# A change to a kernel

A Trainium2 kernel in Tile. Each change is traced through the code before it is run; then its result is given, and at the end why.

## The inputs

From the reference program:

~~~python
D_MODEL = 1024
BATCH = 1
SEQ = 256
DEPTH = 1
ATTN_HEADS = 8
ATTN_WIDTH = D_MODEL // 2
ATTN_HEAD_DIM = ATTN_WIDTH // ATTN_HEADS
MLSTM_HEADS = 4
MLSTM_WIDTH = D_MODEL - ATTN_WIDTH
MLSTM_HEAD_DIM = MLSTM_WIDTH // MLSTM_HEADS
IN_COLS = 3 * ATTN_WIDTH + 2 * MLSTM_WIDTH
CONV_WIDTH = 4
MLSTM_CHUNK = 64
MOBA_BLOCK = 256
MOBA_TOPK = 3
MOBA_QCHUNK = 32
D_FF = ((8 * D_MODEL // 3 + 127) // 128) * 128
N_MOD = 9
EPS = 1e-6
kernel_name = 'hymba_moba_mlstm_macaron_adaln'
_first_inputs = setup_inputs
_narrow_inputs = setup_inputs
~~~

The reference program's inputs, by name, type and shape:

~~~text
x: float32 [1, 256, 1024]
c: float32 [1, 1024]
w_ada: float32 [1, 1024, 9216]
b_ada: float32 [1, 9216]
ffn1_norm: float32 [1, 1024]
ffn1_w_gate: float32 [1, 1024, 2816]
ffn1_w_up: float32 [1, 1024, 2816]
ffn1_w_down: float32 [1, 2816, 1024]
mix_norm: float32 [1, 1024]
w_in: float32 [1, 1024, 2560]
conv_w: float32 [1, 4, 512]
conv_b: float32 [1, 512]
w_q_m: float32 [1, 4, 128, 128]
w_k_m: float32 [1, 4, 128, 128]
w_v_m: float32 [1, 4, 128, 128]
w_if: float32 [1, 1536, 8]
b_if: float32 [1, 8]
mlstm_norm: float32 [1, 512]
mlstm_skip: float32 [1, 512]
attn_norm: float32 [1, 512]
w_out: float32 [1, 1024, 1024]
ffn2_norm: float32 [1, 1024]
ffn2_w_gate: float32 [1, 1024, 2816]
ffn2_w_up: float32 [1, 1024, 2816]
ffn2_w_down: float32 [1, 2816, 1024]
final_norm: float32 [1024]
~~~

## The kernel

This version passes the check below.

~~~python
from contextlib import ExitStack
import numpy as np
import concourse.bass as bass
import concourse.tile as tile
from concourse import mybir
from concourse._compat import with_exitstack
from concourse.masks import make_identity
F32 = mybir.dt.float32
F32R = mybir.dt.float32r
BF16 = mybir.dt.bfloat16
AF = mybir.ActivationFunctionType
ALU = mybir.AluOpType
AX = mybir.AxisListType
P = 128
T = 256
D = 1024
ND = 8
NF = 22
W = T + 2
NH = 4
AH = 8
EPS = 1e-6
NEG = -1e30
C_BADA = 0
C_N1 = 72
C_N2 = 80
C_N3 = 88
C_NF = 96
C_CW = 104
C_CB = 120
C_MN = 124
C_SK = 128
C_AN = 132
C_BIF = 136
NSM = 137
TC = {"schedule_with_timeline_sim": True}
class Ordered:
    def __init__(self, tc, eng):
        self.tc, self.eng, self.on = tc, eng, False
    def __getattr__(self, name):
        f = getattr(self.eng, name)
        def call(*a, **k):
            r = f(*a, **k)
            return self.tc.keep_in_program_order(r) if self.on else r
        return call
@with_exitstack
def layer(ctx: ExitStack, tc: tile.TileContext, i, out: bass.AP):
    nc = tc.nc
    act, dve, pool, pe = (Ordered(tc, e) for e in (nc.scalar, nc.vector, nc.gpsimd, nc.tensor))
    sp = nc.sync
    def ordered(on):
        for e in (act, dve, pool, pe):
            e.on = on
    ordered(True)
    cst = ctx.enter_context(tc.tile_pool(name="cst", bufs=1))
    wp = ctx.enter_context(tc.tile_pool(name="wp", bufs=1))
    tmp = ctx.enter_context(tc.tile_pool(name="tmp", bufs=3))
    psp = ctx.enter_context(tc.tile_pool(name="psp", bufs=1, space=bass.MemoryType.PSUM))
    cnt = [0]
    def nm(s):
        cnt[0] += 1
        return f"{s}_{cnt[0]}"
    BANKS = {"b": 2, "m": 2, "a": 4}
    def bank(tag):
        return psp.tile([P, 512], F32, tag=tag, name=nm("ps" + tag), bufs=BANKS[tag])
    def t256(tag="t", dt=F32, bufs=2):
        return tmp.tile([P, T], dt, tag=tag, name=nm(tag), bufs=bufs)
    def as32(ap):
        return ap.bitcast(F32)
    def const(shape, dt, name):
        return cst.tile(shape, dt, tag=name, name=name)
    def dma(out, in_):
        return tc.keep_in_program_order(sp.dma_start(out, in_))
    def tables(name):
        tc.keep_in_program_order(act.preload_act_table_set(name))
    c_row = wp.tile([1, D], F32, tag="ada", name="c_row", bufs=3)
    x_sb = const([P, ND, T], F32, "x")
    sm = const([P, NSM], F32, "sm")
    dma(c_row, i["c"])
    dma(x_sb[:, 0:4], i["x"][:, 0:4])
    dma(x_sb[:, 4:8], i["x"][:, 4:8])
    dma(sm, i["small"])
    ones_m = const([P, P], F32, "ones_m")
    dve.memset(ones_m, 1.0 / D)
    eps_t = const([P, 1], F32, "eps")
    dve.memset(eps_t, EPS)
    tables("natural_log_exp_and_others")
    zeros = wp.tile([P, 512], F32, tag="prod", name="zeros", bufs=1)
    dve.memset(zeros, 0.0)
    ones_r = const([P, P], F32R, "ones_r")
    dve.tensor_scalar(ones_r, ones_m, float(D), None, ALU.mult)
    c_hl = wp.tile([P, D], F32R, tag="whi", name="c_hl", bufs=5)
    for k in range(2):
        dve.tensor_copy(c_hl[:, k * 512:(k + 1) * 512], zeros)
    c_bc = const([P, D], F32, "c_bc")
    sq = wp.tile([P, 2048], F32, tag="raw", name="sq", bufs=4).rearrange("p (d t) -> p d t", t=T)
    pw = bank("a")
    def warm(n):
        for _ in range(n):
            pe.matmul(pw[:, 0:P], ones_m, ones_m, start=True, stop=True)
    warm(9)
    act.activation(c_hl[0:1], c_row, AF.Copy)
    dve.tensor_tensor(c_hl[32:33], c_row, as32(c_hl[0:1]), ALU.subtract)
    pc = [bank("m") for _ in range(2)]
    for k in range(2):
        pe.matmul(pc[k], ones_r, c_hl[:, k * 512:(k + 1) * 512], start=True, stop=True)
    warm(2)
    act.activation(c_bc[:, 0:512], pc[0], AF.Copy)
    dve.tensor_tensor(sq[:, 0:4], x_sb[:, 0:4], x_sb[:, 0:4], ALU.mult)
    dve.tensor_tensor(sq[:, 0:2], sq[:, 0:2], sq[:, 2:4], ALU.add)
    act.activation(sq[:, 4:8], x_sb[:, 4:8], AF.Square)
    act.activation(c_bc[:, 512:1024], pc[1], AF.Copy)
    dve.tensor_tensor(sq[:, 4:6], sq[:, 4:6], sq[:, 6:8], ALU.add)
    ident = const([P, P], F32, "ident")
    make_identity(nc, ident)
    ident_b = const([P, P], BF16, "ident_b")
    make_identity(nc, ident_b)
    maskq = const([P, P], BF16, "maskq")
    pool.memset(maskq, 0.0)
    pool.affine_select(out=maskq, in_=maskq, compare_op=ALU.is_ge, fill=NEG, base=0,
                       pattern=[[-1, P]], channel_multiplier=1)
    maskt = const([P, T], F32, "maskt")
    pool.memset(maskt, 0.0)
    pool.affine_select(out=maskt, in_=maskt, compare_op=ALU.is_ge, fill=NEG, base=0,
                       pattern=[[1, T]], channel_multiplier=-1)
    ohc = const([P, NH, NH], F32, "ohc")
    pool.memset(ohc, 0.0)
    for h in range(NH):
        pool.memset(ohc[:, h, h:h + 1], 1.0)
    oh32 = const([36, NH, P], F32, "oh32")
    pool.memset(oh32, 0.0)
    for base in (0, 32):
        pool.affine_select(out=oh32, in_=oh32, compare_op=ALU.not_equal, fill=1.0, base=base,
                           pattern=[[1, NH], [0, P]], channel_multiplier=-1)
    ohr = const([36, NH, P], F32R, "ohr")
    dve.tensor_copy(ohr, oh32)
    SP = 1024
    chunks = [i["gu1"][n] for n in range(NF)]
    chunks += [i["dn1"][n] for n in range(11)]
    chunks += [i["wxm"][n] for n in range(2)]
    chunks += [i["wqk"][0], i["wqk"][1], i["wv"][0], i["wqk"][2], i["wqk"][3], i["wv"][1]]
    chunks += [i["wz"][n] for n in range(2)] + [i["wout"][n] for n in range(4)]
    chunks += [i["guA2"][n] for n in range(4)]
    chunks += [i["guB2"][n] for n in range(NF - 3)]
    chunks += [i["dn2"][n] for n in range(11)]
    raws, parts, used = [], [], [0]
    def raw_tile():
        return wp.tile([P, 2048], F32, tag="raw", name=nm("raw"), bufs=4)
    def load_to(n):
        while len(raws) <= min(n, len(chunks) - 1):
            src = chunks[len(raws)]
            n1 = src.shape[-1]
            raw = raw_tile()[:, 0:n1]
            cuts = 1 if len(raws) > 3 else 2
            for k in range(cuts):
                sl = slice(k * n1 // cuts, (k + 1) * n1 // cuts)
                dma(raw[:, sl], src[:, sl])
            raws.append(raw)
    def split_piece():
        if not parts or len(parts[-1]) * SP >= raws[len(parts) - 1].shape[-1]:
            parts.append([])
        raw, w = raws[len(parts) - 1], parts[-1]
        b = len(w) * SP
        m = min(SP, raw.shape[-1] - b)
        hi = wp.tile([P, SP], F32R, tag="whi", name=nm("whi"), bufs=5)
        lo = wp.tile([P, SP], F32R, tag="wlo", name=nm("wlo"), bufs=5)
        src = raw[:, b:b + m]
        act.activation(hi[:, 0:m], src, AF.Copy)
        dve.tensor_tensor(lo[:, 0:m], src, as32(hi[:, 0:m]), ALU.subtract)
        w.append((hi, lo))
    def split_to(n):
        n = min(n, len(chunks) - 1)
        while len(parts) <= n or len(parts[n]) * SP < raws[n].shape[-1]:
            split_piece()
    def weights(ahead=3):
        n = used[0]
        used[0] += 1
        load_to(n + ahead)
        split_to(n + 1)
        return parts[n]
    def part(w, b0, n):
        hi, lo = w[b0 // SP]
        b0 %= SP
        return hi[:, b0:b0 + n], lo[:, b0:b0 + n]
    def mm3(ps, w, b0, xh, xl, start, stop):
        hi, lo = part(w, b0, P)
        pe.matmul(ps, hi, xh, start=start, stop=False, skip_group_check=True)
        pe.matmul(ps, lo, xh, start=False, stop=False, skip_group_check=True)
        pe.matmul(ps, hi, xl, start=False, stop=stop, skip_group_check=True)
    mod = const([P, 72], F32, "mod")
    b1 = const([P, 72], F32, "b1")
    dve.tensor_scalar(b1, sm[:, 0:72], 1.0, None, ALU.add)
    gs = [const([P, ND], F32, f"gs{k}") for k in range(3)]
    sh = [const([P, ND], F32, f"sh{k}") for k in range(3)]
    gt = [const([P, ND], F32, f"gt{k}") for k in range(3)]
    NCOL = [C_N1, C_N2, C_N3]
    def ada(col, on_pool=False):
        t = wp.tile([P, D], F32, tag="ada", name=nm("ada"), bufs=3)
        dma(t, i["ada"][col])
        junk = wp.tile([P, D], BF16, tag="junk", name=nm("junk"), bufs=1)
        dve.scalar_tensor_tensor(junk, t, 1.0, c_bc, ALU.mult, ALU.mult,
                                 accum_out=mod[:, col:col + 1])
    def ada_gate_fin(k):
        s0 = 24 * k + 16
        dve.tensor_tensor(gt[k], mod[:, s0:s0 + 8], b1[:, s0:s0 + 8], ALU.add)
        if k != 1:
            dve.tensor_scalar(gt[k], gt[k], 0.5, None, ALU.mult)
    def scale_fin(k, a=0, b=ND, eng=dve):
        s0 = 24 * k + 8
        if b - a == 1:
            eng.tensor_scalar(gs[k][:, a:b], mod[:, s0 + a:s0 + b], b1[:, s0 + a:s0 + b],
                              sm[:, NCOL[k] + a:NCOL[k] + b], ALU.add, ALU.mult)
            return
        t = tmp.tile([P, ND], F32, tag="fin", name=nm("fin"), bufs=2)
        dve.tensor_tensor(t[:, a:b], mod[:, s0 + a:s0 + b], b1[:, s0 + a:s0 + b], ALU.add)
        dve.tensor_tensor(gs[k][:, a:b], t[:, a:b], sm[:, NCOL[k] + a:NCOL[k] + b], ALU.mult)
    def shift_fin(k, a=0, b=ND, eng=dve):
        s0 = 24 * k
        eng.tensor_tensor(sh[k][:, a:b], mod[:, s0 + a:s0 + b], sm[:, s0 + a:s0 + b], ALU.add)
    def ada_jobs(col, fin):
        r = [lambda on, c=c: ada(col + c, on) for c in range(8)]
        last = r[7]
        r[7] = lambda on: (last(on), fin())
        return r
    def scale_jobs(k):
        return ada_jobs(24 * k + 8, lambda: scale_fin(k))
    def shift_jobs(k):
        return ada_jobs(24 * k, lambda: shift_fin(k))
    def gate_jobs(k):
        return ada_jobs(24 * k + 16, lambda: ada_gate_fin(k))
    def newton(r0, v, shape, tag, eps=EPS):
        q = tmp.tile(shape, F32, tag="nw" + tag, name=nm("nw"), bufs=1)
        dve.scalar_tensor_tensor(q, r0, -0.5, r0, ALU.mult, ALU.mult)
        dve.scalar_tensor_tensor(q, v, eps, q, ALU.add, ALU.mult)
        dve.scalar_tensor_tensor(r0, q, 1.5, r0, ALU.add, ALU.mult)
    def rstd_of(parts, ones=None, tag="m", pre=True, mid=None):
        ps = bank(tag)[:, 0:T]
        for n, s in enumerate(parts):
            pe.matmul(ps, ones_m if ones is None else ones, s, start=(n == 0), stop=(n == len(parts) - 1))
        r = t256("rr", bufs=2)
        l = t256("rl", bufs=1)
        if pre:
            tables("natural_log_exp_and_others")
        act.activation(l, ps, AF.Ln, bias=eps_t)
        act.activation(r, l, AF.Exp, scale=-0.5)
        if mid:
            mid()
        newton(r, ps, [P, T], "x")
        return r
    hh = const([P, ND, W], F32R, "hh")
    hl = const([P, ND, W], F32R, "hl")
    def norm_whole(k, d, r):
        t = const([P, T], F32, "h_whole")
        dve.scalar_tensor_tensor(t, x_sb[:, d], gs[k][:, d:d + 1], r, ALU.mult, ALU.mult)
        act.activation(t, t, AF.Identity, bias=sh[k][:, d:d + 1])
        return t
    def norm_h(k, d, r):
        t = t256("ht", bufs=3)
        dve.scalar_tensor_tensor(t, x_sb[:, d], gs[k][:, d:d + 1], r, ALU.mult, ALU.mult)
        act.activation(hh[:, d, 0:T], t, AF.Identity, bias=sh[k][:, d:d + 1])
        dve.scalar_tensor_tensor(hl[:, d, 0:T], t, sh[k][:, d:d + 1], as32(hh[:, d, 0:T]), ALU.add, ALU.subtract)
    def pre_h(k, d):
        act.activation(hh[:, d, 0:T], x_sb[:, d], AF.Copy, scale=gs[k][:, d:d + 1])
        dve.scalar_tensor_tensor(hl[:, d, 0:T], x_sb[:, d], gs[k][:, d:d + 1], as32(hh[:, d, 0:T]),
                                 ALU.mult, ALU.subtract)
    def pre_shift(k):
        for c in range(2):
            act.activation(hh[:, :, T + c], sh[k], AF.Copy)
            dve.tensor_tensor(hl[:, :, T + c], sh[k], as32(hh[:, :, T + c]), ALU.subtract)
    def hilo(hi, lo, src):
        act.activation(hi, src, AF.Copy)
        dve.tensor_tensor(lo, src, as32(hi), ALU.subtract)
    acc = const([P, T], F32, "acc")
    def add_sq(d, eng):
        s = t256("sq", bufs=3)
        act.activation(s, x_sb[:, d], AF.Square)
        if d == 0:
            eng.tensor_copy(acc, s)
        elif d < ND - 1:
            eng.tensor_tensor(acc, acc, s, ALU.add)
        return s
    def residual(d, ps, g, k):
        dve.scalar_tensor_tensor(x_sb[:, d], ps, g[:, d:d + 1], x_sb[:, d], ALU.mult, ALU.add)
        if k is None:
            s = add_sq(d, pool)
            pool.tensor_scalar(fin_u[0][:, d], x_sb[:, d], sm[:, C_NF + d:C_NF + d + 1], None, ALU.mult)
            return s
        if d == ND - 1:
            s = add_sq(d, pool)
            pre_h(k, d)
        else:
            pre_h(k, d)
            s = add_sq(d, pool)
        return s
    fin_u = [None]
    def finish(gh, gl, ft, g, u):
        s = t256("sl")
        act.activation(s, g, AF.Silu)
        m = t256("gm")
        dve.tensor_tensor(m, s, u, ALU.mult)
        hilo(gh[:, ft], gl[:, ft], m)
    def finish_pre(gh, gl, ft, g, u, r):
        c = tmp.tile([P, 1], F32, tag="col", name=nm("col"), bufs=3)
        act.activation(c, g[:, T:T + 1], AF.Copy)
        t = t256("ht", bufs=3)
        dve.tensor_tensor(t, r, g[:, 0:T], ALU.mult)
        s = t256("sl")
        act.activation(s, t, AF.Silu, bias=c)
        t2 = t256("ht", bufs=3)
        dve.tensor_tensor(t2, r, u[:, 0:T], ALU.mult)
        m = t256("gm")
        dve.scalar_tensor_tensor(m, t2, u[:, T:T + 1], s, ALU.add, ALU.mult)
        hilo(gh[:, ft], gl[:, ft], m)
    ring = ["b", "m", "a", "a", "b", "m", "a", "a"]
    def ffn(k, nxt):
        nfa = 3
        with tc.tile_pool(name=f"g{k}", bufs=1) as gp:
            g2 = gp.tile([P, NF, 2, T], F32R, name=f"g2{k}")
            gh, gl = g2[:, :, 0], g2[:, :, 1]
            if k == 0:
                half = gp.tile([P, 8, 2 * T], F32, name="half")
                def adas(d):
                    ada(d, d > 0)
                    ada(8 + d)
                def fins(d):
                    scale_fin(0, d, d + 1)
                    shift_fin(0, d, d + 1)
                    norm_h(0, d, r1)
                def first(w, ps, x):
                    for ft in range(8):
                        for g in range(2):
                            pe.matmul(ps[ft][:, g * T:(g + 1) * T], w[:, (ft * 2 + g) * P:(ft * 2 + g + 1) * P], x,
                                      start=(g == 0), stop=False, skip_group_check=True)
                def outer(w, ps, d, stop, done=None):
                    for ft in range(8):
                        for g in range(2):
                            mm3(ps[ft][:, g * T:(g + 1) * T], w, (ft * 2 + g) * P, hh[:, d, 0:T], hl[:, d, 0:T],
                                start=False, stop=stop)
                        if done:
                            done(ft)
                def inner(w, f2, pb, d0, stop):
                    for d in range(4):
                        for g in range(2):
                            mm3(pb[:, g * T:(g + 1) * T], w, ((f2 * 4 + d) * 2 + g) * P, hh[:, d0 + d, 0:T],
                                hl[:, d0 + d, 0:T], start=(d == 0 and g == 0), stop=(stop and d == 3))
                def keep(ft):
                    if ft % 2:
                        act.activation(half[:, ft], ps[ft], AF.Copy)
                    else:
                        dve.tensor_copy(half[:, ft], ps[ft])
                ps = [bank(t) for t in ring]
                r1 = rstd_of([sq[:, d] for d in (0, 1, 4, 5)], pre=False,
                             mid=lambda: (warm(16), ada(8), ada(0), load_to(0), scale_fin(0, 0, 1, pool),
                                         shift_fin(0, 0, 1, pool)))
                h0 = norm_whole(0, 0, r1)
                parts.append([raws[0][:, k * SP:(k + 1) * SP] for k in range(2)])
                used[0] += 1
                for d in range(4):
                    ordered(d == 0)
                    if d < 3:
                        adas(d + 1)
                        load_to(d + 1)
                        fins(d + 1)
                        split_to(d + 1)
                        w = parts[d]
                        used[0] += d > 0
                    else:
                        w = weights()
                    if d == 0:
                        first(raws[0], ps, h0)
                    else:
                        outer(w, ps, d, False, keep if d == 3 else None)
                    if d == 1:
                        hilo(hh[:, 0, 0:T], hl[:, 0, 0:T], h0)
                ps = [bank(t) for t in ring]
                for j in range(4):
                    w = weights()
                    adas(4 + j)
                    fins(4 + j)
                    for f2 in range(2):
                        inner(w, f2, ps[2 * j + f2], 0, False)
                for d in range(4, 8):
                    w = weights()
                    if d > 5:
                        side(1, 0)
                    outer(w, ps, d, d == 7)
                late = [lambda ft=ft, pb=pb: finish(gh, gl, 8 + ft, pb[:, 0:T], pb[:, T:2 * T])
                        for ft, pb in enumerate(ps)]
                for j in range(4):
                    late.pop(0)()
                    late.pop(0)()
                    w = weights()
                    side(1, 1)
                    for f2 in range(2):
                        ft = 2 * j + f2
                        pb = bank(ring[ft])
                        inner(w, f2, pb, 4, True)
                        o = half[:, ft]
                        dve.tensor_tensor(o, o, pb, ALU.add)
                        finish(gh, gl, ft, o[:, 0:T], o[:, T:2 * T])
                late = []
                nfa = 16
            else:
                ps = [bank(t) for t in ("b", "b", "a", "a", "a", "a")]
                for d in range(ND):
                    if d % 2 == 0:
                        w = weights()
                    for n in range(6):
                        mm3(ps[n][:, 0:W], w, (d % 2 * 6 + n) * P, hh[:, d], hl[:, d],
                            start=(d == 0), stop=(d == ND - 1))
                    if d == 3:
                        r = rstd_of([acc, nxt_sq[0]])
                late = [lambda ft=ft: finish_pre(gh, gl, ft, ps[2 * ft], ps[2 * ft + 1], r) for ft in range(3)]
            for ft in range(nfa, NF):
                if late:
                    late.pop(0)()
                w = weights()
                if late:
                    late.pop(0)()
                side(*QF[k])
                if k == 0:
                    pb = bank(ring[ft % 8])
                    for d in range(ND):
                        for g in range(2):
                            mm3(pb[:, g * T:(g + 1) * T], w, (d * 2 + g) * P, hh[:, d, 0:T], hl[:, d, 0:T],
                                start=(d == 0 and g == 0), stop=(d == ND - 1))
                    finish(gh, gl, ft, pb[:, 0:T], pb[:, T:2 * T])
                else:
                    pb = [bank("maba"[ft % 4 - 3]) for g in range(2)]
                    for g in range(2):
                        for d in range(ND):
                            mm3(pb[g][:, 0:W], w, (g * ND + d) * P, hh[:, d], hl[:, d],
                                start=(d == 0), stop=(d == ND - 1))
                    finish_pre(gh, gl, ft, pb[0], pb[1], r)
            tables("natural_log_exp_and_others")
            w, rest = None, []
            for d in range(ND):
                pd = bank(ring[d % 8])
                for ft in range(NF):
                    b = d * NF + ft
                    if b % 16 == 0:
                        w = weights()
                        side(*QD[k][b // 16 % 2])
                    hi, lo = part(w, (b % 16) * P, P)
                    pe.matmul(pd, hi, g2[:, ft], start=(ft == 0), stop=(ft == NF - 1), skip_group_check=True)
                    rest.append(lambda lo=lo, ft=ft, pd=pd: pe.matmul(
                        pd[:, 0:T], lo, gh[:, ft], start=False, stop=(ft == NF - 1), skip_group_check=True))
                    while rest and (ft < NF - 4 or ft == NF - 1):
                        rest.pop(0)()
                dve.scalar_tensor_tensor(x_sb[:, d], pd[:, T:2 * T], gt[k][:, d:d + 1], x_sb[:, d], ALU.mult, ALU.add)
                nxt_sq[0] = residual(d, pd[:, 0:T], gt[k], nxt)
                if d == 6 and nxt is not None:
                    pre_shift(nxt)
    nxt_sq = [None]
    QF, QD, jobs = ((1,), (), (0,)), (((1,), (1, 0)), ((), ()), ((), ())), []
    def side(*on):
        for o in on:
            if jobs:
                jobs.pop(0)(o)
    jobs += scale_jobs(1) + gate_jobs(0) + shift_jobs(1) + gate_jobs(1) + scale_jobs(2) + shift_jobs(2)
    ffn(0, 1)
    px = [bank("a") for _ in range(4)]
    for c in range(2):
        w = weights()
        side(1)
        for d4 in range(4):
            d = c * 4 + d4
            for h in range(NH):
                mm3(px[h][:, 0:W], w, d4 * 512 + h * P, hh[:, d], hl[:, d], start=(d == 0), stop=(d == 7))
            if d == 0:
                r = rstd_of([acc, nxt_sq[0]], pre=False)
    with tc.tile_pool(name="mix", bufs=1) as mp:
        mixer(tc, nc, i, mp, locals())
    with tc.tile_pool(name="fin", bufs=1) as fp:
        u = fin_u[0] = fp.tile([P, ND, T], F32, name="u_out")
        jobs += gate_jobs(2)
        ffn(2, None)
        r = rstd_of([acc, nxt_sq[0]], pre=False)
        r2 = r.unsqueeze(1).to_broadcast([P, 2, T])
        for d in range(0, ND, 2):
            dve.tensor_tensor(u[:, d:d + 2], u[:, d:d + 2], r2, ALU.mult)
            (sp, nc.scalar)[d // 2 % 2].dma_start(out[:, d:d + 2], u[:, d:d + 2])
def mixer(tc, nc, i, mp, L):
    act, dve, pool, pe, sp = L["act"], L["dve"], L["pool"], L["pe"], L["sp"]
    nm, bank, t256, as32, dma = L["nm"], L["bank"], L["t256"], L["as32"], L["dma"]
    weights, part, mm3, hilo = L["weights"], L["part"], L["mm3"], L["hilo"]
    sm, hh, hl, tmp, eps_t = L["sm"], L["hh"], L["hl"], L["tmp"], L["eps_t"]
    residual, newton, rstd_of, tables = L["residual"], L["newton"], L["rstd_of"], L["tables"]
    ident, ident_b, maskq, maskt, ohc, ohr = (L[k] for k in ("ident", "ident_b", "maskq", "maskt", "ohc", "ohr"))
    nxt_sq, r, px, acc2 = L["nxt_sq"], L["r"], L["px"], L["acc"]
    side, jobs = L["side"], L["jobs"]
    def mt(shape, name, dt=F32, tag=None, bufs=1):
        return mp.tile(shape, dt, name=nm(name), tag=tag or name, bufs=bufs)
    def tiles(*done):
        w = weights()
        for g in range(2):
            pb = bank("b")
            for d in range(8):
                mm3(pb[:, 0:W], w, (g * 8 + d) * P, hh[:, d], hl[:, d], start=(d == 0), stop=(d == 7))
            done[g](pb)
            yield
    def shifted(dst):
        def done(pb):
            col = tmp.tile([P, 1], F32, tag="col", name=nm("col"), bufs=3)
            act.activation(col, pb[:, T:T + 1], AF.Copy)
            t = t256("ht", bufs=3)
            dve.tensor_tensor(t, r, pb[:, 0:T], ALU.mult)
            act.activation(dst, t, AF.Identity, bias=col)
        return done
    ones_h = mt([P, P], "ones_h")
    pool.memset(ones_h, 2.0 / D)
    wTv = L["raw_tile"]()
    dma(wTv, i["wm"])
    wT = wTv[:, 0:1536].rearrange("p (n e) -> p n e", e=P)
    wv0 = wTv[:, 1536:2048].rearrange("p (n e) -> p n e", e=P)
    wif = tmp.tile([P, 12, 40], F32, tag="wif", name="wif", bufs=1)
    dma(wif, i["wif"])
    wfold = mt([P, 1344], "wfold", tag="cn")
    wg = wfold[:, 0:320].rearrange("p (n c) -> p n c", c=40)
    wqk = wfold[:, 320:832].rearrange("p (n c) -> p n c", c=P)
    wv = wfold[:, 832:1344].rearrange("p (n c) -> p n c", c=P)
    def fold():
        pg = bank("a")
        for h in range(NH):
            pe.matmul(pg[:, h * 40:(h + 1) * 40], wT[:, h], wif[:, h * 3], start=(h == 0), stop=False,
                      skip_group_check=True)
            pe.matmul(pg[:, h * 40:(h + 1) * 40], wT[:, 4 + h], wif[:, h * 3 + 1], start=False, stop=True,
                      skip_group_check=True)
            pe.matmul(pg[:, 160 + h * 40:160 + (h + 1) * 40], wT[:, 8 + h], wif[:, h * 3 + 2], start=False,
                      stop=True, skip_group_check=True)
        act.activation(wfold[:, 0:320], pg[:, 0:320], AF.Copy)
        pqk = bank("a")
        for h in range(NH):
            pe.matmul(pqk[:, h * P:(h + 1) * P], wT[:, h], wT[:, 4 + h], start=(h == 0), stop=(h == NH - 1),
                      skip_group_check=True)
        act.activation(wfold[:, 320:832], pqk, AF.Copy, scale=float(P) ** -0.5)
        vmean = mt([P, NH], "vmean")
        dve.tensor_reduce(vmean, wv0, AX.X, ALU.add)
        dve.tensor_scalar(vmean, vmean, 1.0 / P, None, ALU.mult)
        for h in range(NH):
            dve.tensor_scalar(wv[:, h], wv0[:, h], vmean[:, h:h + 1], None, ALU.subtract)
    xm = mt([P, NH, T + 3], "xm", tag="A")
    dve.memset(xm[:, :, 0:3], 0.0)
    xc = mt([P, NH, T], "xc")
    def conv(h):
        col = tmp.tile([P, 1], F32, tag="col", name=nm("col"), bufs=3)
        act.activation(col, px[h][:, T:T + 1], AF.Copy)
        t = t256("ht", bufs=3)
        dve.tensor_tensor(t, r, px[h][:, 0:T], ALU.mult)
        act.activation(xm[:, h, 3:T + 3], t, AF.Identity, bias=col)
        cv = t256("gm")
        cw = C_CW + h * 4
        pool.tensor_scalar(cv, xm[:, h, 0:T], sm[:, cw:cw + 1], sm[:, C_CB + h:C_CB + h + 1], ALU.mult, ALU.add)
        for k in range(1, 4):
            dve.scalar_tensor_tensor(cv, xm[:, h, k:k + T], sm[:, cw + k:cw + k + 1], cv, ALU.mult, ALU.add)
        act.activation(xc[:, h], cv, AF.Silu)
    vm = mt([P, 2, NH, P], "vm")
    def m_values():
        for s in range(2):
            pv = bank("m")
            for h in range(NH):
                pe.matmul(pv[:, h * P:(h + 1) * P], xm[:, h, 3 + s * P:3 + (s + 1) * P], wv[:, h],
                          start=(h == 0), stop=(h == NH - 1), skip_group_check=True)
            act.activation(vm[:, s], pv, AF.Copy)
    qk = mt([P, NH, T], "qk")
    def m_queries():
        for h2 in range(2):
            pq = bank("m")
            for h in (2 * h2, 2 * h2 + 1):
                pe.matmul(pq[:, h % 2 * T:(h % 2 + 1) * T], wqk[:, h], xc[:, h], start=(h % 2 == 0), stop=True,
                          skip_group_check=True)
            act.activation(qk[:, 2 * h2:2 * h2 + 2], pq, AF.Copy)
    rows = mt([36, T], "rows", F32R)
    dve.tensor_scalar(rows, maskt[0:36], 0.0, None, ALU.mult)
    def spread(src):
        act.activation(rows[0:4], src, AF.Copy)
        dve.tensor_tensor(rows[32:36], src, as32(rows[0:4]), ALU.subtract)
    st = {}
    lneps = mt([NH, 1], "lneps")
    pool.memset(lneps, float(np.log(EPS)))
    def gates():
        pgt = bank("m")
        for h in range(NH):
            pe.matmul(pgt[0:40, 0:T], wg[:, 4 + h], xm[:, h, 3:T + 3], start=(h == 0), stop=False,
                      skip_group_check=True)
            pe.matmul(pgt[0:40, 0:T], wg[:, h], xc[:, h], start=False, stop=(h == NH - 1), skip_group_check=True)
        bi, bf = sm[0:4, C_BIF:C_BIF + 1], sm[32:36, C_BIF:C_BIF + 1]
        ee = mt([NH, T], "ee", tag="R2")
        act.activation(ee, pgt[32:36, 0:T], AF.Abs, bias=bf)
        tables("natural_log_exp_and_others")
        act.activation(ee, ee, AF.Exp, scale=-1.0)
        gf = mt([NH, T], "gf", tag="R1")
        dve.tensor_scalar(gf, pgt[32:36, 0:T], bf, 0.0, ALU.add, ALU.min)
        lg = mt([NH, T], "lg", tag="R4")
        act.activation(lg, ee, AF.Ln, bias=1.0)
        u1 = mt([NH, T], "u1", tag="R3")
        dve.tensor_scalar(u1, ee, 1.0, -1.0, ALU.add, ALU.add)
        dve.tensor_tensor(u1, u1, ee, ALU.subtract)
        dve.tensor_tensor(gf, gf, u1, ALU.add)
        dve.tensor_tensor(gf, gf, lg, ALU.subtract)
        F = mt([NH, T], "F", tag="R2")
        dve.tensor_tensor_scan(F, gf, gf, 0.0, ALU.add, ALU.bypass)
        na = st["na"] = mt([NH, T], "na", tag="R3")
        dve.scalar_tensor_tensor(na, F, bi, pgt[0:4, 0:T], ALU.subtract, ALU.subtract)
        nM = mt([NH, T], "nM", tag="R4")
        dve.tensor_tensor_scan(nM, na, na, 0.0, ALU.min, ALU.bypass)
        spread(nM)
        em = st["em"] = mt([NH, T], "em", tag="R1")
        dve.tensor_tensor(em, nM, F, ALU.subtract)
        act.activation(em, em, AF.Exp, scale=2.0, bias=lneps)
        dve.tensor_scalar(em, em, 1e-30, 1e30, ALU.max, ALU.min)
    nac = mt([P, 8], "nac")
    wE = [mt([P, 384], f"wE{h}") for h in range(NH)]
    def decays():
        na = st["na"]
        pa = bank("m")
        for s in range(2):
            pe.matmul(pa[:, s * 4:s * 4 + 4], na[:, s * P:(s + 1) * P], ident[0:4, 0:4], start=(s == 0),
                      stop=(s == 1), skip_group_check=True)
        dve.tensor_copy(nac, pa[:, 0:8])
        for h2 in range(2):
            pM = bank("m")
            for h in (2 * h2, 2 * h2 + 1):
                pe.matmul(pM[:, h % 2 * T:(h % 2 + 1) * T], ohr[:, h], rows, start=(h % 2 == 0), stop=True,
                          skip_group_check=True)
            for h in (2 * h2, 2 * h2 + 1):
                for s in range(2):
                    n = T - s * P
                    dve.scalar_tensor_tensor(wE[h][:, s * T:s * T + n],
                                             pM[:, h % 2 * T + s * P:(h % 2 + 1) * T],
                                             nac[:, s * 4 + h:s * 4 + h + 1], maskt[:, 0:n], ALU.subtract, ALU.min)
                act.activation(wE[h], wE[h], AF.Exp)
    cn = mt([P, NH, T], "cn")
    def m_scores(h):
        pS = bank("m")
        pe.matmul(pS[:, 0:T], xc[:, h, 0:P], qk[:, h], start=True, stop=False, skip_group_check=True)
        pe.matmul(pS[:, T:384], xc[:, h, P:T], qk[:, h, P:T], start=False, stop=True, skip_group_check=True)
        dve.tensor_tensor(wE[h], wE[h], pS[:, 0:384], ALU.mult)
    def m_sums(h):
        if h == 0:
            st["prow"] = bank("a")
        prow = st["prow"]
        pn = bank("b" if h == 3 else "m")
        pe.matmul(pn[:, 0:T], vm[:, 0, h], wE[h][:, 0:T], start=True, stop=False, skip_group_check=True)
        pe.matmul(pn[:, P:T], vm[:, 1, h], wE[h][:, T:384], start=False, stop=True, skip_group_check=True)
        pe.matmul(prow[0:4, 0:T], ohc[:, h], wE[h][:, 0:T], start=(h == 0), stop=False, skip_group_check=True)
        pe.matmul(prow[0:4, P:T], ohc[:, h], wE[h][:, T:384], start=False, stop=(h == NH - 1),
                  skip_group_check=True)
        act.activation(cn[:, h], pn[:, 0:T], AF.Copy)
        s = st["sq", h] = t256("sq", bufs=3)
        act.activation(s, cn[:, h], AF.Square)
    def m_vars(h):
        pe.matmul(st["prow"][0:4, T:2 * T], ohc[:, h], st["sq", h], start=False, stop=(h == NH - 1),
                  skip_group_check=True)
    def m_factors():
        prow, em = st["prow"], st["em"]
        dd = mt([NH, T], "dd", tag="R2")
        act.activation(dd, prow[0:4, 0:T], AF.Square, scale=EPS ** 0.5)
        dve.tensor_tensor(dd, dd, em, ALU.max)
        vv = mt([NH, T], "vv", tag="R3")
        dve.scalar_tensor_tensor(vv, prow[0:4, T:2 * T], 1.0 / P, dd, ALU.mult, ALU.add)
        rs = mt([NH, T], "rs", tag="R1")
        act.activation(rs, vv, AF.Ln)
        act.activation(rs, rs, AF.Exp, scale=-0.5)
        newton(rs, vv, [NH, T], "r", 0.0)
        spread(rs)
    mix0 = [mt([P, T], name, F32R) for name in ("mix0h", "mix0l")]
    def mix(k):
        return mix0 if k == 0 else (hh[:, k, 0:T], hl[:, k, 0:T])
    zs = mt([P, NH, T], "zs")
    def z_silu(h2):
        z2 = zs[:, 2 * h2:2 * h2 + 2]
        tc.keep_in_program_order(act.activation(z2, z2, AF.Silu))
    def m_out_pre(h):
        dve.scalar_tensor_tensor(cn[:, h], cn[:, h], sm[:, C_MN + h:C_MN + h + 1], zs[:, h], ALU.mult, ALU.mult)
        pool.tensor_tensor(xc[:, h], xc[:, h], zs[:, h], ALU.mult)
    def m_spread():
        st["pb"] = [bank("b") for _ in range(2)]
        for h in range(NH):
            pe.matmul(st["pb"][h // 2][:, h % 2 * T:(h % 2 + 1) * T], ohr[:, h], rows, start=(h % 2 == 0), stop=True,
                      skip_group_check=True)
    def m_out(h):
        t1 = t256("ht", bufs=3)
        dve.tensor_tensor(t1, cn[:, h], st["pb"][h // 2][:, h % 2 * T:(h % 2 + 1) * T], ALU.mult)
        dve.tensor_tensor(t1, t1, xc[:, h], ALU.add)
        hilo(*mix(4 + h), t1)
    sc = 64 ** -0.5
    va = mt([P, 2, 512], "va")
    oa = mt([P, 4, T + 3], "oa", tag="A")
    def queries(j):
        qa, ka = st["qk", j] = mt([P, T], "qa", bufs=2), mt([P, T], "ka", bufs=2)
        return tiles(shifted(qa), shifted(ka))
    def scores(j):
        qa, ka = st["qk", j]
        ps = [bank("a"), bank("a")]
        for e in range(2):
            rw = slice(e * 64, e * 64 + 64)
            pe.matmul(ps[e][:, 0:P], qa[rw, 0:P], ka[rw, 0:P], start=True, stop=False,
                      skip_group_check=True)
            pe.matmul(ps[e][:, P:384], qa[rw, P:T], ka[rw], start=False, stop=False,
                      skip_group_check=True)
        for e in range(2):
            pe.matmul(ps[e][:, 0:P], ident_b, maskq, start=False, stop=True, skip_group_check=True)
            pe.matmul(ps[e][:, T:384], ident_b, maskq, start=False, stop=True, skip_group_check=True)
        mx = tmp.tile([P, 4], F32, tag="mx", name=nm("mx"), bufs=2)
        for e in range(2):
            dve.tensor_reduce(mx[:, e:e + 1], ps[e][:, 0:P], AX.X, ALU.max, negate=True)
            dve.tensor_reduce(mx[:, 2 + e:3 + e], ps[e][:, P:384], AX.X, ALU.max, negate=True)
        dve.tensor_scalar(mx, mx, sc, None, ALU.mult)
        pr = st["pr", j] = mt([P, 2, 384], "pr", bufs=2)
        su = tmp.tile([P, 4], F32, tag="su", name=nm("su"), bufs=2)
        ri = tmp.tile([P, 4], F32, tag="ri", name=nm("ri"), bufs=2)
        for e in range(2):
            act.activation(pr[:, e, 0:P], ps[e][:, 0:P], AF.Exp, bias=mx[:, e:e + 1], scale=sc,
                           accum_out=su[:, e:e + 1])
            act.activation(pr[:, e, P:384], ps[e][:, P:384], AF.Exp, bias=mx[:, 2 + e:3 + e], scale=sc,
                           accum_out=su[:, 2 + e:3 + e])
        dve.reciprocal(ri, su)
        for e in range(2):
            dve.tensor_scalar(pr[:, e, 0:P], pr[:, e, 0:P], ri[:, e:e + 1], None, ALU.mult)
            dve.tensor_scalar(pr[:, e, P:384], pr[:, e, P:384], ri[:, 2 + e:3 + e], None, ALU.mult)
    def values(c):
        v = [t256("gm"), t256("gm")]
        yield from tiles(shifted(v[0]), shifted(v[1]))
        pt = bank("a")
        for s in range(2):
            for g in range(2):
                pe.transpose(pt[:, (s * 2 + g) * P:(s * 2 + g + 1) * P], v[g][:, s * P:(s + 1) * P], ident)
        act.activation(va[:, :, c * T:(c + 1) * T], pt.rearrange("p (s c) -> p s c", s=2), AF.Copy)
        yield
    def turn(j):
        for e in range(2):
            pt = bank("a")
            for b in range(3):
                pe.transpose(pt[:, b * P:(b + 1) * P], st["pr", j][:, e, b * P:(b + 1) * P], ident)
            pT = st["pT", j, e] = mt([P, 384], "pT", tag=f"pT{e}", bufs=2)
            act.activation(pT, pt[:, 0:384], AF.Copy)
    def weigh(j):
        po = bank("a")
        for e in range(2):
            pT = st["pT", j, e]
            rw = slice(e * 64, e * 64 + 64)
            vs = slice(j * P + e * 64, j * P + e * 64 + 64)
            pe.matmul(po[rw, 0:T], va[:, 0, vs], pT[:, 0:T], start=True, stop=False, skip_group_check=True)
            pe.matmul(po[rw, P:T], va[:, 1, vs], pT[:, T:384], start=False, stop=True, skip_group_check=True)
        act.activation(oa[:, j, 0:T], po[:, 0:T], AF.Copy)
        s = st["osq"] = t256("sq", bufs=3)
        act.activation(s, oa[:, j, 0:T], AF.Square)
        if j == 0:
            pool.tensor_copy(acc2, s)
        elif j < 3:
            pool.tensor_tensor(acc2, acc2, s, ALU.add)
    def a_out():
        r2 = rstd_of([acc2, st["osq"]], ones_h, "a", pre=False)
        for j in range(4):
            o = oa[:, j, 0:T]
            dve.scalar_tensor_tensor(o, o, sm[:, C_AN + j:C_AN + j + 1], r2, ALU.mult, ALU.mult)
            if j == 0:
                hilo(*mix(0), o)
    side(1, 0)
    g = queries(0)
    conv(0)
    next(g)
    conv(1)
    next(g)
    fold()
    side(1, 0)
    g = queries(1)
    conv(2)
    next(g)
    conv(3)
    next(g)
    g0 = values(0)
    side(0, 1)
    next(g0)
    gates()
    next(g0)
    scores(0)
    m_queries()
    g = queries(2)
    side(0, 1)
    next(g)
    next(g0)
    m_values()
    decays()
    next(g)
    scores(1)
    turn(0)
    g = queries(3)
    side(0, 1)
    next(g)
    weigh(0)
    m_scores(0)
    m_scores(1)
    next(g)
    turn(1)
    scores(2)
    m_scores(2)
    g0 = values(1)
    side(0, 1)
    next(g0)
    weigh(1)
    scores(3)
    m_sums(0)
    next(g0)
    turn(2)
    m_scores(3)
    m_sums(1)
    g = tiles(shifted(zs[:, 0]), shifted(zs[:, 1]))
    side(1)
    next(g)
    next(g0)
    turn(3)
    weigh(2)
    for e in (pe, act, dve):
        e.on = True
    weigh(3)
    m_sums(2)
    m_vars(0)
    a_out()
    next(g)
    act.on = dve.on = False
    m_sums(3)
    m_vars(1)
    m_vars(2)
    for h in range(NH):
        act.activation(xc[:, h], xc[:, h], AF.Copy, scale=sm[:, C_SK + h:C_SK + h + 1])
    g = tiles(shifted(zs[:, 2]), shifted(zs[:, 3]))
    side(1)
    next(g)
    m_vars(3)
    m_factors()
    z_silu(0)
    next(g)
    z_silu(1)
    for h in range(NH):
        m_out_pre(h)
    for j in range(1, 4):
        hilo(*mix(j), oa[:, j, 0:T])
    po = [bank(t) for t in ("m", "m", "a", "a")]
    for c in range(4):
        w = weights()
        pe.on = c < 2
        for k2 in range(2):
            k = c * 2 + k2
            for d in range(8):
                mm3(po[d // 2][:, (d % 2) * T:(d % 2 + 1) * T], w, (k2 * 8 + d) * P, *mix(k),
                    start=(c == 0 and k2 == 0 and d % 2 == 0), stop=(c == 3 and k2 == 1))
                if (k, d) == (2, 7):
                    m_spread()
                    for h in range(NH):
                        m_out(h)
    side(*[0] * len(jobs))
    L["pre_shift"](2)
    for d in range(8):
        nxt_sq[0] = residual(d, po[d // 2][:, (d % 2) * T:(d % 2 + 1) * T], L["gt"][1], 2)
def _pack(a):
    f = np.float32
    def c(x):
        return np.ascontiguousarray(x)
    def cols(v):
        return v.reshape(-1, P).T
    r = {}
    r["x"] = c(a["x"][0].T.reshape(ND, P, T).transpose(1, 0, 2))
    r["c"] = c(a["c"].reshape(1, D))
    r["ada"] = c(a["w_ada"][0].T.reshape(72, P, D))
    sm = np.zeros((P, NSM), f)
    sm[:, 0:72] = cols(a["b_ada"][0])
    sm[:, C_N1:C_N1 + 8] = cols(a["ffn1_norm"][0])
    sm[:, C_N2:C_N2 + 8] = cols(a["mix_norm"][0])
    sm[:, C_N3:C_N3 + 8] = cols(a["ffn2_norm"][0])
    sm[:, C_NF:C_NF + 8] = cols(a["final_norm"])
    sm[:, C_CW:C_CW + 16] = a["conv_w"][0].reshape(4, NH, P).transpose(2, 1, 0).reshape(P, 16)
    sm[:, C_CB:C_CB + 4] = cols(a["conv_b"][0])
    sm[:, C_MN:C_MN + 4] = cols(a["mlstm_norm"][0])
    sm[:, C_SK:C_SK + 4] = cols(a["mlstm_skip"][0])
    sm[:, C_AN:C_AN + 4] = cols(a["attn_norm"][0])
    sm[0:4, C_BIF] = a["b_if"][0][0:4]
    sm[32:36, C_BIF] = a["b_if"][0][4:8]
    r["small"] = sm
    for n, k in (("1", "ffn1"), ("2", "ffn2")):
        gu = np.stack([a[f"{k}_w_gate"][0], a[f"{k}_w_up"][0]])
        gu = gu.reshape(2, ND, P, NF, P).transpose(2, 1, 3, 0, 4)
        whole = gu.transpose(2, 0, 1, 3, 4).reshape(NF, P, 2048)
        if n == "1":
            def outer(d, f):
                return [gu[:, k, f:f + 8].reshape(P, 2048) for k in range(d, d + 4)]
            def inner(d, f):
                return [gu[:, d:d + 4, k:k + 2].transpose(0, 2, 1, 3, 4).reshape(P, 2048) for k in range(f, f + 8, 2)]
            r["gu1"] = c(np.stack(outer(0, 0) + inner(0, 8) + outer(4, 8) + inner(4, 0) + list(whole[16:])))
        else:
            r["guA2"] = c(gu[:, :, 0:3].reshape(P, 4, 2, 768).transpose(1, 0, 2, 3).reshape(4, P, 1536))
            r["guB2"] = c(whole.reshape(NF, P, ND, 2, P)[3:].transpose(0, 1, 3, 2, 4).reshape(NF - 3, P, 2048))
        dn = a[f"{k}_w_down"][0].reshape(NF, P, ND, P).transpose(2, 0, 1, 3)
        r["dn" + n] = c(dn.reshape(11, 16, P, P).transpose(0, 2, 1, 3).reshape(11, P, 2048))
    wi = a["w_in"][0].reshape(ND, P, 20, P)
    def kouter(w):
        return c(w.reshape(2, 4, P, 512).transpose(0, 2, 1, 3).reshape(2, P, 2048))
    def columns(*tiles):
        return [wi[:, :, [k, l]].transpose(1, 2, 0, 3).reshape(P, 2048) for k, l in tiles]
    r["wqk"] = c(np.stack(columns((0, 4), (1, 5), (2, 6), (3, 7))))
    r["wv"] = c(np.stack(columns((8, 9), (10, 11))))
    r["wxm"] = kouter(wi[:, :, 12:16])
    r["wz"] = c(np.stack(columns((16, 17), (18, 19))))
    r["wout"] = c(a["w_out"][0].reshape(4, 2, P, D).transpose(0, 2, 1, 3).reshape(4, P, 2048))
    q, k, v = a["w_q_m"][0], a["w_k_m"][0], a["w_v_m"][0]
    wm = np.concatenate([q.transpose(0, 2, 1), k.transpose(0, 2, 1), v.transpose(0, 2, 1)])
    r["wm"] = c(np.concatenate([wm, v]).transpose(1, 0, 2).reshape(P, 2048))
    wif = np.zeros((P, 12, 40), f)
    w = a["w_if"][0].reshape(12, P, 8).transpose(1, 0, 2)
    wif[:, :, 0:4] = w[:, :, 0:4]
    wif[:, :, 32:36] = w[:, :, 4:8]
    r["wif"] = wif
    return r
def kernel(**inputs):
    import concourse.bacc as bacc
    from concourse.bass_utils import run_bass_kernel_spmd
    arrays = _pack({k: np.asarray(v) for k, v in inputs.items()})
    nc = bacc.Bacc("TRN2", target_bir_lowering=False, num_devices=1)
    ins = {k: nc.dram_tensor("in_" + k, v.shape, mybir.dt.from_np(v.dtype), kind="ExternalInput").ap()
           for k, v in arrays.items()}
    out = nc.dram_tensor("out", (P, ND, T), F32, kind="ExternalOutput").ap()
    with tile.TileContext(nc, **TC) as tc:
        layer(tc, ins, out)
    r = run_bass_kernel_spmd(nc, [{"in_" + k: v for k, v in arrays.items()}], core_ids=[0])
    o = r.results[0]["out"]
    return np.ascontiguousarray(o.transpose(2, 1, 0).reshape(1, T, D))
~~~

## The check

Each version is built for the chip and then run in the instruction-level simulator with its race detector on. The run must end, and the outputs must be finite and agree with the reference within bounds. A version can fail by a data race, a semaphore race, a deadlock, NaN or inf, wrong values, a read of memory that it has not written, or a refusal by the build. The simulator fills memory that was never written with NaN and refuses most reads of bytes that still belong to an earlier tile. Tile gives a tile its slot at its first write; tiles of one tag take their slots in the order in which the code first writes them, while other ready work may be reordered; a deadlock over slots is found when the kernel is built.

## Change 1, to the kernel above

~~~diff
--- before.py
+++ after.py
@@ -105,11 +105,13 @@
     for k in range(2):
         pe.matmul(pc[k], ones_r, c_hl[:, k * 512:(k + 1) * 512], start=True, stop=True)
     warm(2)
-    act.activation(c_bc[:, 0:512], pc[0], AF.Copy)
+    for k in range(2):
+        act.activation(c_bc[:, k * 512:(k + 1) * 512], pc[k], AF.Copy)
     dve.tensor_tensor(sq[:, 0:4], x_sb[:, 0:4], x_sb[:, 0:4], ALU.mult)
     dve.tensor_tensor(sq[:, 0:2], sq[:, 0:2], sq[:, 2:4], ALU.add)
     act.activation(sq[:, 4:8], x_sb[:, 4:8], AF.Square)
-    act.activation(c_bc[:, 512:1024], pc[1], AF.Copy)
+    b1 = const([P, 72], F32, "b1")
+    dve.tensor_scalar(b1, sm[:, 0:72], 1.0, None, ALU.add)
     dve.tensor_tensor(sq[:, 4:6], sq[:, 4:6], sq[:, 6:8], ALU.add)
     ident = const([P, P], F32, "ident")
     make_identity(nc, ident)
@@ -133,7 +135,6 @@
         pool.affine_select(out=oh32, in_=oh32, compare_op=ALU.not_equal, fill=1.0, base=base,
                            pattern=[[1, NH], [0, P]], channel_multiplier=-1)
     ohr = const([36, NH, P], F32R, "ohr")
-    dve.tensor_copy(ohr, oh32)
     SP = 1024
     chunks = [i["gu1"][n] for n in range(NF)]
     chunks += [i["dn1"][n] for n in range(11)]
@@ -188,8 +189,6 @@
         pe.matmul(ps, lo, xh, start=False, stop=False, skip_group_check=True)
         pe.matmul(ps, hi, xl, start=False, stop=stop, skip_group_check=True)
     mod = const([P, 72], F32, "mod")
-    b1 = const([P, 72], F32, "b1")
-    dve.tensor_scalar(b1, sm[:, 0:72], 1.0, None, ALU.add)
     gs = [const([P, ND], F32, f"gs{k}") for k in range(3)]
     sh = [const([P, ND], F32, f"sh{k}") for k in range(3)]
     gt = [const([P, ND], F32, f"gt{k}") for k in range(3)]
@@ -356,7 +355,7 @@
                 parts.append([raws[0][:, k * SP:(k + 1) * SP] for k in range(2)])
                 used[0] += 1
                 for d in range(4):
-                    ordered(d == 0)
+                    ordered(d < 3)
                     if d < 3:
                         adas(d + 1)
                         load_to(d + 1)
@@ -372,6 +371,7 @@
                         outer(w, ps, d, False, keep if d == 3 else None)
                     if d == 1:
                         hilo(hh[:, 0, 0:T], hl[:, 0, 0:T], h0)
+                        act.activation(ohr, oh32, AF.Copy)
                 ps = [bank(t) for t in ring]
                 for j in range(4):
                     w = weights()
@@ -381,24 +381,24 @@
                         inner(w, f2, ps[2 * j + f2], 0, False)
                 for d in range(4, 8):
                     w = weights()
-                    if d > 5:
-                        side(1, 0)
+                    side(1)
                     outer(w, ps, d, d == 7)
-                late = [lambda ft=ft, pb=pb: finish(gh, gl, 8 + ft, pb[:, 0:T], pb[:, T:2 * T])
-                        for ft, pb in enumerate(ps)]
+                late = [lambda ft=ft: finish(gh, gl, 8 + ft, ps[ft][:, 0:T], ps[ft][:, T:2 * T])
+                        for ft in (2, 3, 6, 7, 0, 1, 4, 5)]
                 for j in range(4):
-                    late.pop(0)()
-                    late.pop(0)()
+                    if j < 2:
+                        late.pop(0)()
+                        late.pop(0)()
                     w = weights()
-                    side(1, 1)
+                    if j == 3:
+                        side(1)
                     for f2 in range(2):
                         ft = 2 * j + f2
-                        pb = bank(ring[ft])
+                        pb = bank("a")
                         inner(w, f2, pb, 4, True)
                         o = half[:, ft]
                         dve.tensor_tensor(o, o, pb, ALU.add)
                         finish(gh, gl, ft, o[:, 0:T], o[:, T:2 * T])
-                late = []
                 nfa = 16
             else:
                 ps = [bank(t) for t in ("b", "b", "a", "a", "a", "a")]
@@ -417,9 +417,10 @@
                 w = weights()
                 if late:
                     late.pop(0)()
-                side(*QF[k])
+                if k or ft > 16:
+                    side(*QF[k])
                 if k == 0:
-                    pb = bank(ring[ft % 8])
+                    pb = bank("aaaabm"[ft - 16])
                     for d in range(ND):
                         for g in range(2):
                             mm3(pb[:, g * T:(g + 1) * T], w, (d * 2 + g) * P, hh[:, d, 0:T], hl[:, d, 0:T],
@@ -457,12 +458,12 @@
         for o in on:
             if jobs:
                 jobs.pop(0)(o)
-    jobs += scale_jobs(1) + gate_jobs(0) + shift_jobs(1) + gate_jobs(1) + scale_jobs(2) + shift_jobs(2)
+    jobs += gate_jobs(0) + scale_jobs(1) + shift_jobs(1) + gate_jobs(1) + scale_jobs(2) + shift_jobs(2)
     ffn(0, 1)
     px = [bank("a") for _ in range(4)]
     for c in range(2):
         w = weights()
-        side(1)
+        side(1, 0)
         for d4 in range(4):
             d = c * 4 + d4
             for h in range(NH):
@@ -807,7 +808,7 @@
     m_scores(3)
     m_sums(1)
     g = tiles(shifted(zs[:, 0]), shifted(zs[:, 1]))
-    side(1)
+    side(1, 0, 0)
     next(g)
     next(g0)
     turn(3)
@@ -840,6 +841,7 @@
     po = [bank(t) for t in ("m", "m", "a", "a")]
     for c in range(4):
         w = weights()
+        side(0)
         pe.on = c < 2
         for k2 in range(2):
             k = c * 2 + k2
~~~

### Trace

**Step 1. The diff, hunk by hunk.**
- H1: both `c_bc` copies from `pc[0]`, `pc[1]` (tag "m") are now adjacent on ScalarE; `b1` (cst) is written earlier.
- H2: the VectorE copy `ohr <- oh32` is removed.
- H3: the old `b1` definition is removed.
- H4: `ordered(d < 3)`: program order is kept for d = 0, 1, 2.
- H5: `act.activation(ohr, oh32, AF.Copy)` is added at d == 1.
- H6: `side` counts change; `late` runs in the order 2,3,6,7,0,1,4,5, with four popped in the j loop; `pb` is always tag "a"; `late = []` is gone.
- H7: `side` is skipped for k=0, ft=16; the bank is `"aaaabm"[ft-16]`.
- H8: `gate_jobs(0)` comes before `scale_jobs(1)`; `side(1, 0)` in the px loop.
- H9: `side(1, 0, 0)` in the mixer.
- H10: `side(0)` in the `wout` loop.

**Step 2. H1 and H3.** `b1` reads `sm`, loaded by the earlier `dma(sm, i["small"])`. Its first reader is `scale_fin(0, 0, 1, pool)` in `mid`, later in the text. Both halves of `c_bc` are written before `ada(8)`. The `pc` matmuls wait on `c_hl`, whose ScalarE write precedes the copies, so the queue has no backward wait. SBUF use is unchanged.

**Step 3. H2 and H5.** `ohr` and `oh32` are both `[36, NH, P]`, in SBUF, starting at partition 0. ScalarE writing float32r has the form of `act.activation(hi, src, AF.Copy)` in `hilo`; the values 0 and 1 are exact. The first reader is `pM` in `decays`, far later. The ScalarE neighbours are the `hilo` copy of `h0` and `norm_h(0, 3)`. `oh32` depends only on early GpSimd instructions, so this wait cannot close a cycle.

**Step 4. H4.** Can the stricter order deadlock? Program-order edges point forward in the text, so only a slot whose release stands later in the text could block.
- Tag "raw" (4 slots): `sq` and raw0..raw2 fill it. `load_to(3)` at d=2 takes the slot of `sq`, released by the matmuls in `rstd_of`.
- Tags "whi"/"wlo" (5 each): `c_hl`, chunk 1 (two pieces) and chunk 2 (two pieces) fill "whi". At d=2, chunk 3 takes the slot of `c_hl` and chunk 1's first piece, read by `outer` at d=1, earlier.
- Tag "ada" (3): each tile is read by the instruction just after its DMA.

Every release precedes its claim.

**Step 5. H6 and H7, PSUM slots.** The second `ps` follows `ring`: ps0 b, ps1 m, ps2 a, ps3 a, ps4 b, ps5 m, ps6 a, ps7 a. All eight banks are held.
- j=0 pops ps2, ps3; `pb` for ft 0 and 1 take those two "a" slots.
- j=1 pops ps6, ps7; ft 2 and 3 take them.
- j=2 and j=3: ft 4..7 reuse the slots of ft 0..3, each released by its `dve.tensor_tensor(o, o, pb, ALU.add)`.
- ft=16 pops ps0, ps1; ft=17 pops ps4, ps5. ft 16..19 use "a", ft 20 uses "b", ft 21 uses "m", after both tags are free. The index `ft - 16` runs 0..5 over six letters.

The lambdas read `ps[ft]` late; in the k == 0 branch `ps` is not rebound after the second list. All of g2[8..15] (10,11,14,15,8,9,12,13) are written before the down projection reads them. Each `pb` starts with `start=(d == 0 and g == 0)`; the Trainium skill, "PSUM — Partial Sum Buffer", states that this clears the written bits of the whole bank, so g=1 overwrites. No fault here.

**Step 6. Job count in `ffn(0, 1)`.** The list has 48 jobs: 1–8 gate0, 9–16 scale1, 17–24 shift1, 25–32 gate1, 33–40 scale2, 41–48 shift2.
- d=4..7: 4 jobs. j == 3: 1 more, total 5.
- ft=17..21 with `QF[0] = (1,)`: 5 more, total 10.

`ada_gate_fin(0)` runs with job 8, at ft=19, before the first read of `gt[0]`.

**Step 7. The down projection.** `b = d*22 + ft`; `side` fires at b = 0, 16, …, 160, with `QD[0]` giving 1 job for even `b // 16` and 2 for odd.

| b | d | total |
|---|---|---|
| 0 | 0 | 11 |
| 16 | 0 | 13 |
| 32 | 1 | 14 |
| 48 | 2 | 16 |
| 64 | 2 | 17 |
| 80 | 3 | 19 |
| 96 | 4 | 20 |
| 112 | 5 | 22 |
| 128 | 5 | 23 |
| 144 | 6 | 25 |
| 160 | 7 | 26 |

In the original the total before this loop was 4 + 8 + 6 = 18, so scale1 (then jobs 1–8) and gate0 were both finished.

**Step 8. Is `gs[1]` written before its first read?** The only writer is `scale_fin(1)`, attached to the last scale job by `r[7] = lambda on: (last(on), fin())`. That is job 16, popped at b=48, which is d=2, ft=4. After the ft loop of d=0 stands `residual(d, pd[:, 0:T], gt[k], nxt)` with `nxt = 1`, which calls `pre_h(1, 0)`:
`act.activation(hh[:, d, 0:T], x_sb[:, d], AF.Copy, scale=gs[k][:, d:d + 1])`.
At that point 13 jobs are done. At d=1, 14 are done. So `gs[1][:, 0:1]` and `gs[1][:, 1:2]` are read, on ScalarE and by the VectorE `scalar_tensor_tensor`, before any instruction in the text writes the tile. Dependencies follow the access history, so the later write is ordered after these reads, and no schedule supplies the data. The tile has no slot yet either, since a slot comes at the first write. This is a read of unwritten memory on every schedule. How the builder treats a read with no earlier write is not in the printed lines.

**Step 9. Remaining deadlines.**
- `pre_shift(1)` runs after d=6 with total 25 ≥ 24, so `sh[1]` is written.
- The px loop adds 2 × 2: total 30.
- The mixer adds six pairs (42), then `side(1, 0, 0)` (45), `side(1)` (46). In the `wout` loop c=0 gives 47 and c=1 gives 48; for c=2, 3 `if jobs` makes `side` empty.
- `gt[1]` (job 32), `gs[2]` (job 40) and `sh[2]` (job 48) precede `pre_shift(2)` and the final `residual` calls.
- `jobs += gate_jobs(2)` is consumed at ft=3..10 of `ffn(2, None)`, since `k` is truthy.

These all hold.

**Step 10. Forecast.** The bank, slot and ordering changes close in steps 2–5, and the later job deadlines close in step 9. The one certain fault is step 8: `gs[1]` is read as the scale operand at d=0 and d=1 of the first down projection, while `scale_fin(1)` is not traced until d=2. The first event is the read of never-written memory; NaN in `hh` and `hl`, and from there in the output, would only follow from it. The version is expected to fail by that read.

Verdict before the run: it reads memory that it has not written, or goes out of bounds (chance of passing: 3 in 100).

### Result

The version read memory that it had not written, or went out of bounds.

~~~text
RuntimeError: Attempt to read data for sbuf tensor gs1_151 (id: 26) accessed memory that's uninitialized
~~~

## Trying a fix

Step 8 found this fault: `gs1_151` is `gs[1]`, read uninitialized because step 7 reaches only 13 jobs in d=0. A repair can supply job 16 before that residual; `QF[0]` does so and leaves H6, H7 and the job order intact.

~~~diff
--- before.py
+++ after.py
@@ -454,5 +454,5 @@
                     pre_shift(nxt)
     nxt_sq = [None]
-    QF, QD, jobs = ((1,), (), (0,)), (((1,), (1, 0)), ((), ()), ((), ())), []
+    QF, QD, jobs = ((1, 0), (), (0,)), (((1,), (1, 0)), ((), ()), ((), ())), []
     def side(*on):
         for o in on:
~~~

Five `side` calls at ft=17 to 21 now take ten jobs: 15 before the down projection, 16 at b=0 and 18 at b=16. Thus `gt[0]` and `gs[1]` precede the d=0 residual, and `sh[1]` precedes `pre_shift(1)`. Later totals only grow, so the list empties earlier. No tile or bank is added. The remaining risk is a fault in the mixer or later that the early stop hid. Chance of passing: 90 in 100.

The patched version passed the check.

The pass confirms that job 16 is now traced before the first `pre_h(1, 0)`; no chip ran it. This cures the fault. It gives up some of the thinning: ft=17..21 take two jobs each, and the list empties at the first pop of `side(1, 0, 0)`, so H9's two added pops and H10's `side(0)` do nothing. Dropping `if j == 3` would also reach 16, at b=16. No hunk is proven alone.

## Why change 1 failed

Tile draws dependencies from the order in which accesses are traced, so a read waits only on a write traced earlier. In the passing kernel the same `pre_h` lines were protected by `scale_jobs(1)` being jobs 1 to 8, with 18 popped before that loop.

A chip would be harmed too (not run): stale SBUF bytes would scale `hh[:, 0]`, `hh[:, 1]` and the matching `hl`.

The trace in hindsight. Step 8 decided it, resting on the job counts of steps 6 and 7, which recount correctly. Step 8 left open how the builder treats a read with no earlier write; the message settles it: the kernel was built and the simulator stopped at the read. Step 4 is false in one detail: `c_row` also has the tag "ada", and it is not read by the instruction just after its DMA. Its two readers, the writes of `c_hl[0:1]` and `c_hl[32:33]`, still stand before the first `ada` call, so the step's conclusion holds. Step 3 rested on likeness to `hilo` for the ScalarE write of `ohr`; the patched version keeps that line, and the bank order of step 5, and its pass settles both for the simulator only.

To carry over. When a change reorders or thins a queue of deferred jobs, count the pops and find, for each tile finished by a job, whether that job is traced before the tile's first reader.
